# A change to a kernel

A Trainium2 kernel in raw Bass. Each change is traced through the code before it is run; then its result is given, and at the end why.

## The inputs

From the reference program:

~~~python
D_MODEL = 1024
BATCH = 1
SEQ = 1024
DEPTH = 1
DEC_BATCH = 8
DEC_SEQ = 8
PAST_LEN = 256
PAGE_SIZE = 128
BRANCH_W = D_MODEL // 2
GLA_H = 4
GLA_DK = BRANCH_W // (2 * GLA_H)
GLA_DV = BRANCH_W // GLA_H
GLA_LR = 16
GLA_TAU = 16.0
GLA_CHUNK = 64
FOX_HD = 64
FOX_H = BRANCH_W // FOX_HD
FOX_QBLK = 128
CONV_D = BRANCH_W
CONV_W = 3
N_BRANCH = 3
N_EXPERTS = 16
N_GROUPS = 4
EXP_PER_GROUP = N_EXPERTS // N_GROUPS
TOP_K = 2
D_EXPERT = D_MODEL // 4
LN_EPS = 1e-5
DEEPNORM_ALPHA = (2 * DEPTH) ** 0.25
DEEPNORM_BETA = (8 * DEPTH) ** -0.25
IN_SPLITS = (
    ('gla_q', GLA_H * GLA_DK), ('gla_k', GLA_H * GLA_DK), ('gla_v', GLA_H * GLA_DV),
    ('gla_a', GLA_LR), ('gla_r', GLA_H * GLA_DV),
    ('fox_q', FOX_H * FOX_HD), ('fox_k', FOX_H * FOX_HD), ('fox_v', FOX_H * FOX_HD),
    ('fox_f', FOX_H),
    ('conv_b', CONV_D), ('conv_c', CONV_D), ('conv_h', CONV_D),
    ('gate', N_BRANCH * D_MODEL),
)
D_IN = sum(n for _, n in IN_SPLITS)
~~~

The reference program's inputs, by name, type and shape:

~~~text
x_prompt: float32 [1, 1024, 1024]
x_sample: float32 [8, 8, 1024]
cache_fox_k: float32 [1, 20, 128, 8, 64]
cache_fox_v: float32 [1, 20, 128, 8, 64]
cache_fox_logf: float32 [1, 20, 128, 8]
state_gla: float32 [1, 8, 4, 64, 128]
state_conv: float32 [1, 8, 2, 512]
page_table: int32 [8, 2]
w_in: float32 [1, 1024, 7704]
w_gla_a2: float32 [1, 16, 256]
b_gla_a: float32 [1, 256]
gla_norm_g: float32 [1, 512]
b_fox_f: float32 [1, 8]
conv_w: float32 [1, 3, 512]
w_branch: float32 [1, 3, 512, 1024]
w_out: float32 [1, 1024, 1024]
ln1_g: float32 [1, 1024]
ln1_b: float32 [1, 1024]
w_router: float32 [1024, 16]
b_router: float32 [16]
w_e_gate: float32 [1, 16, 1024, 256]
w_e_up: float32 [1, 16, 1024, 256]
w_e_down: float32 [1, 16, 256, 1024]
ln2_g: float32 [1, 1024]
ln2_b: float32 [1, 1024]
~~~

## The kernel

This version passes the check below. Parts that the changes do not touch are left out, as marked.

~~~python
from contextlib import ExitStack
import concourse.bass as bass
import numpy as np
from concourse import mybir
F32 = mybir.dt.float32
F32R = mybir.dt.float32r
I32 = mybir.dt.int32
U32 = mybir.dt.uint32
BF16 = mybir.dt.bfloat16
ALU = mybir.AluOpType
ACT = mybir.ActivationFunctionType
X = mybir.AxisListType.X
D = 1024
KC = D // 128
SEQ = 1024
DB, DT = 8, 8
TOK = SEQ + DB * DT
BW = 512
H_GLA, DK, DV = 4, 64, 128
LR = 16
H_FOX, HD = 8, 64
CHUNK = 64
PAGE = 128
NPAGE = 2
# ... lines 25 to 28 left out
NT = 9
# ... lines 30 to 35 left out
    def __init__(self, eng, sem, start=0):
        self.eng, self.sem, self.n = eng, sem, start
# ... lines 38 to 44 left out
    last = [n for n in nums if n + 1 not in nums]
# ... lines 46 to 56 left out
SLAB = 3 * KC * 128
def weight_views(sh, blocks, chunks):
    two = [part[:, :].rearrange("p (r b k n) -> p r b k n", r=2, b=blocks, k=chunks) for part in (sh.slab_hi, sh.slab_lo)]
    return sh.slab_raw[:, :].rearrange("p (b k n) -> p b k n", b=blocks, k=chunks), two[0], two[1]
# ... lines 61 to 69 left out
def stage_front(nc, sh):
    NCH = SEQ // CHUNK
    RW, RH, RO = 2, 4, 4
    W1, WH = KC * 128, RH * KC * 128
# ... lines 74 to 112 left out
    with ExitStack() as ctx:
        def sb(name, shape, dt=F32):
            return ctx.enter_context(nc.sbuf_tensor("fr_" + name, shape, dt))
        def sem(name):
            return sh.sem("fr_" + name)
# ... lines 118 to 124 stand in the diff
        rest = [wide[:, 4 * NT * DV + TOK * i:4 * NT * DV + TOK * i + TOK] for i in range(5)]
        rs, q, kin, kend = rest[0:2], rest[2], rest[3], rest[4]
        kez_s = kend[0:64, 0:DB * 128].rearrange("p (b n) -> p b n", b=DB)
        T = sb("T", [128, 3, TOK])
# ... lines 129 to 135 stand in the diff
        c_run, c_neg = z, a
        u_s = u[:, SEQ + 2:TOK + 18].rearrange("p (b s) -> p b s", b=DB)
        y_s = y[:, SEQ:TOK].rearrange("p (b s) -> p b s", b=DB)
        qz = sb("qz", [128, 9 * 64])
        kT = sb("kT", [128, 2, 128])
        att, att_s = sb("att", [128, 2, 2, 128]), sb("att_s", [64, 2, 64])
        mask, mask_s = sb("mask", [128, 128], I32), sb("mask_s", [64, 64], I32)
        decay, row_b = sb("decay", [128, NCH + DB]), sb("row_b", [64, DB])
        b_end = sb("b_end", [128, NCH + DB])
# ... lines 145 to 150 left out
        (const, pool_s, cleared, x_tr, x_head, x_tail, w_head, w_tail, unit_mm, s_out, b2_mm, b2_free,
         c_in, act_s, dve_s, sp_ready, lf_ready, c_ready, lf_out, z_ready, b_ready, e12, e3, e4,
         k_ready, q_ready, att_mm, att_ready, kt_out, ds_mm, s_ready, o_mm, o_out, dss_mm, s0_new, kes_ready,
         sg_ready, ss_ready, root_ready, on_ready, oh_ready, ol_ready, st_ready) = (sem(n) for n in (
# ... lines 155 to 157 left out
             "kt_out", "ds_mm", "s_ready", "o_mm", "o_out", "dss_mm", "s0_new", "kes_ready", "sg_ready",
             "ss_ready", "root_ready", "on_ready", "oh_ready", "ol_ready", "st_ready"))
        c_st, sm_st, state_in, gla_st, state_st = (sh.dma_sem("fr_" + n) for n in ("c_st", "sm_st", "state_in", "gla_st", "state_st"))
        o_st = [sh.dma_sem(f"fr_o_st{i}") for i in range(RO)]
        x_in, w_in = ([sem(f"{n}{i}") for i in range(m)] for n, m in (("x_in", NT), ("w_in", RW)))
# ... lines 163 to 165 left out
        sh.front = Shared()
        sh.front.x_in = x_in
        sh.front.units, sh.front.chunks, sh.front.bank2 = (unit_mm, len(units)), (ol_ready, len(chunk)), (b2_free, len(bank2))
        sh.front.unit_free = [(unit_free[i], len(range(i, len(units), 2))) for i in range(2)]
        sh.front.o_st = [(o_st[r], 32 * (len(chunk) // RO)) for r in range(RO)]
        sh.front.gla_st, sh.front.c_st, sh.front.s0_new, sh.front.o_out = (gla_st, 16 * 8), (c_st, 32), (s0_new, 8), (o_out, 2 * NT)
# ... lines 172 to 174 left out
                return sh.ps[0:128 if g < 8 else 64, n % 2, 0:256]
            return sh.ps[:, n % 2, 0:GROUPS[g][1]]
        def freed(eng, kind, i, g):
            n = first_unit[kind, i] + g
# ... lines 179 to 184 stand in the diff
            ch(eng.memset(sh.ident[:, :], 0.0))
            ch(eng.affine_select(out=sh.ident[:, :], in_=sh.ident[:, :], compare_op=ALU.not_equal,
                                 fill=1.0, base=0, pattern=[[-1, 128]], channel_multiplier=1))
            eng.memset(w_raw[:, 0], 0.0).then_inc(cleared, 1)
# ... lines 189 to 211 left out
            for buf in (att[:, :, :, :], att_s[:, :, :], qz[:, :], ss[:, :], S[:, :, :]):
# ... lines 213 to 224 left out
            eng.dma_start(sh.c_dram[1], c_neg).then_inc(c_st, 16)
            eng.wait_ge(lf_out, 1)
            eng.dma_start(sh.prompt_fox_logf[0, 0].rearrange("(t p) h -> p t h", p=128), lf_tm[:, 0:8, :]).then_inc(sm_st, 16)
# ... lines 228 to 247 stand in the diff
                        store_conv(2 * p + 1, i - 3)
            eng.wait_ge(b2_free, bank2["st", 3, 0] + 1)
            eng.dma_start(sh.prompt_conv[0, 0], st_tm[0:2, :]).then_inc(state_st, 16)
            eng.dma_start(sh.sample_conv[0].rearrange("b j c -> (b j) c"), st_tm[2:NS, :]).then_inc(state_st, 16)
            eng.wait_ge(state_st, 32)
            eng.wait_ge(gla_st, 16 * 8)
# ... lines 254 to 256 left out
        def _(eng):
# ... lines 258 to 262 left out
            def load_block(n):
                if n >= RW:
                    eng.wait_ge(w_tail, n - RW + 1)
                eng.dma_start(w_raw[:, n % RW], sh.w_in[0, :, blocks[n]:blocks[n] + 128].rearrange("(k p) n -> p k n", p=128)
                              ).then_inc(w_in[n % RW], 16)
# ... lines 268 to 270 left out
            for col, at, n in ((FF, 0, H_FOX), (GA, 32, LR)):
                eng.dma_start(w_raw[:, 0, :, at:at + n], sh.w_in[0, :, col:col + n].rearrange("(k p) n -> p k n", p=128)
# ... lines 273 to 287 left out
        def _(eng):
            def work(n, k0, k1):
# ... lines 290 to 301 left out
                elif kind == "v":
                    b, m = place_of(block_of[kind, i]), 128 if g < 8 else 64
                    for k in range(k0, k1):
                        for j, (x, w) in enumerate(((sh.xh, w_hi), (sh.xl, w_hi), (sh.xh, w_lo))):
                            mm = eng.matmul(out, x[:, k, 128 * g:128 * g + m], w[:, b:b + 2, k, :],
                                            start=(k == 0 and j == 0), stop=(k == KC - 1 and j == 2), skip_group_check=True)
                else:
                    b, (t0, tn) = place_of(block_of[kind, i]), GROUPS[g]
                    for k in range(k0, k1):
                        for j, (w, x) in enumerate(((w_hi, sh.xh), (w_hi, sh.xl), (w_lo, sh.xh))):
                            mm = eng.matmul(out, w[:, b, k, :], x[:, k, t0:t0 + tn],
                                            start=(k == 0 and j == 0), stop=(k == KC - 1 and j == 2), skip_group_check=True)
# ... lines 314 to 353 left out
            def transpose_out(p, i):
# ... lines 355 to 358 left out
                    n = 128 if t < 8 else 64
                    mm = eng.transpose(sh.ps[:, 2, 128 * (t % 4):128 * (t % 4) + n], v[0:n, p, t, 128 * h:128 * h + 128],
                                       sh.ident[0:n, 0:n])
# ... lines 362 to 374 stand in the diff
                if t >= 1:
# ... lines 376 to 406 stand in the diff
                    eng.wait_ge(kes_ready, p + 1)
                    eng.wait_ge(s_ready, s_count(p, NCH))
# ... lines 409 to 416 stand in the diff
                for t in ts:
                    transpose_x(t)
                eng.wait_ge(x_tail, 6 * (g + 1))
# ... lines 420 to 429 left out
            for p in range(2):
# ... lines 431 to 445 left out
                for b2 in range(4):
                    new_sample_state(p, b2)
                    fill(p, 3 * NT + b2)
# ... lines 449 to 464 left out
        def _(eng):
            def head(n):
# ... lines 467 to 472 left out
                eng.wait_ge(w_in[n % RW], 16 * (n // RW + 1) + (16 if n % RW == 0 else 0))
                eng.activation(w_hi[:, place_of(n)], w_raw[:, n % RW], ACT.Copy).then_inc(w_head, 1)
            def x_heads(e0, e1):
                for e in range(e0, e1):
# ... lines 477 to 479 left out
                    eng.activation(sh.xh[:, 4 * half:4 * half + 4, 128 * t:128 * t + n],
                                   sh.ps[:, 2 + e % 6, :].rearrange("p (k n) -> p k n", k=4)[:, :, 0:n],
                                   ACT.Copy).then_inc(x_head, 1)
            def place(n):
# ... lines 484 to 488 left out
                if kind == "s":
                    if g == 0:
                        eng.wait_ge(c_in, 96)
                    eng.activation(gaT[:, t0:t0 + tn], bank[32:48, :], ACT.Copy).then_inc(s_out, 1)
# ... lines 493 to 500 left out
                elif kind == "v":
                    eng.activation(v[0:128 if g < 8 else 64, i, g, :], bank, ACT.Copy).then_inc(free, 1)
# ... lines 503 to 507 left out
                elif kind == "c":
# ... lines 509 to 511 left out
                    eng.activation(c_sb[i][:, t0:t0 + tn], bank, ACT.Copy).then_inc(free, 1)
# ... lines 513 to 518 left out
            def out_head(c, src):
                if c >= RO:
                    eng.wait_ge(o_st[c % RO], 32 * (c // RO))
                eng.activation(oh[:, c % RO, 0:src.shape[1]], src, ACT.Copy).then_inc(oh_ready, 1)
            def serve(p, slot):
                for n in finished(p, slot):
                    place(n)
            def copy_state(c):
                eng.wait_ge(b2_mm, bank2["st", c, 0] + 1)
                eng.activation(st_tm[:, 128 * c:128 * c + 128], sh.ps[0:NS, 2, 0:128], ACT.Copy).then_inc(b2_free, 1)
# ... lines 529 to 540 stand in the diff
                out_head(chunk["o", p, i], rs[i // 3][:, t0:t0 + tn])
            def first(kind, i):
                return first_unit[kind, i]
            ch = Chain(eng, act_s)
            def magnitude(p):
                if p == 1:
                    eng.wait_ge(gla_st, 64)
# ... lines 548 to 590 left out
            for p in range(2):
# ... lines 592 to 597 left out
                for b2 in range(4):
                    serve(p, 3 * NT + b2)
# ... lines 600 to 627 left out
        def _(eng):
            ch = Chain(eng, dve_s)
            def tail(n):
# ... lines 631 to 635 left out
                eng.tensor_tensor(w_lo[:, place_of(n)], w_raw[:, n % RW], f32(w_hi[:, place_of(n)]), ALU.subtract).then_inc(w_tail, 1)
            def x_tails(e0, e1):
                for e in range(e0, e1):
                    t, half = divmod(e, 2)
                    n = 128 if t < 8 else 64
                    at = (slice(None), slice(4 * half, 4 * half + 4), slice(128 * t, 128 * t + n))
                    eng.wait_ge(x_head, e + 1)
                    eng.tensor_tensor(sh.xl[at], sh.ps[:, 2 + e % 6, :].rearrange("p (k n) -> p k n", k=4)[:, :, 0:n],
                                      f32(sh.xh[at]), ALU.subtract).then_inc(x_tail, 1)
            def place(n, between=None):
# ... lines 646 to 649 left out
                    eng.wait_ge(unit_mm, n + 1)
                if kind == "k":
                    eng.wait_ge(e12, 2 * i + 2)
                    eng.wait_ge(e4, i + 1)
                    if i == 0 and g == 0:
                        eng.wait_ge(c_st, 32)
                    if i == 1 and g == 0:
                        eng.wait_ge(o_mm, NT)
                        eng.wait_ge(dss_mm, 4)
                    eng.tensor_tensor(kin[:, t0:t0 + tn], bank, T[:, 2, t0:t0 + tn], ALU.mult)
                    eng.tensor_tensor(kend[:, t0:t0 + tn], bank, T[:, 0, t0:t0 + tn], ALU.mult).then_inc(free, 1)
                    if g == 2:
                        for m in range(3):
                            freed(eng, "k", i, m)
                        eng.sem_inc(k_ready, 1)
                elif kind == "q":
                    eng.scalar_tensor_tensor(out=q[:, t0:t0 + tn], in0=bank, scalar=DK ** -0.5, in1=T[:, 1, t0:t0 + tn],
                                             op0=ALU.mult, op1=ALU.mult).then_inc(free, 1)
                    if g == 2:
# ... lines 669 to 672 left out
                        else:
                            eng.wait_ge(gla_st, 32)
                            ch(eng.memset(S[:, 0, :], 0.0))
                        eng.sem_inc(s_ready, 1)
                        eng.tensor_copy(qz[:, :].rearrange("p (b s) -> p b s", s=72)[:, :, 0:DT],
# ... lines 678 to 704 left out
            def convolve(c, between):
# ... lines 706 to 710 left out
                for j in (1, 2):
                    eng.scalar_tensor_tensor(out=y[:, 0:SEQ], in0=u[:, j:j + SEQ], scalar=tap[j], in1=y[:, 0:SEQ],
                                             op0=ALU.mult, op1=ALU.add)
                    ch(eng.scalar_tensor_tensor(out=y_s, in0=u_s[:, :, j:j + DT], scalar=tap[j], in1=y_s,
                                                op0=ALU.mult, op1=ALU.add))
# ... lines 716 to 729 left out
            def log_decay(p):
# ... lines 731 to 733 left out
                eng.tensor_tensor_scan(T[:, 0, :], again[:, :], T[:, 2, :], 0.0, ALU.mult, ALU.add).then_inc(b_ready, 1)
            def to_chunk_end(p):
                eng.wait_ge(e12, 2 * p + 2)
                ch(eng.tensor_copy(decay[:, 0:NCH], T[:, 1, CHUNK - 1:SEQ:CHUNK]))
                ch(eng.tensor_copy(decay[:, NCH:], T[:, 1, SEQ + DT - 1:TOK:DT]))
                ch(eng.tensor_copy(b_end[:, 0:NCH], T[:, 0, CHUNK - 1:SEQ:CHUNK]))
                ch(eng.tensor_copy(b_end[:, NCH:], T[:, 0, SEQ + DT - 1:TOK:DT]))
                bp = T[:, 0, 0:SEQ].rearrange("p (c s) -> p c s", s=CHUNK)
                bs = T[:, 0, SEQ:TOK].rearrange("p (c s) -> p c s", s=DT)
                ch(eng.tensor_tensor(bp, bp, b_end[:, 0:NCH].unsqueeze(2).broadcast_to([128, NCH, CHUNK]), ALU.subtract))
                eng.tensor_tensor(bs, bs, b_end[:, NCH:].unsqueeze(2).broadcast_to([128, DB, DT]),
                                  ALU.subtract).then_inc(e3, 1)
            def small_sums():
# ... lines 747 to 749 left out
                ch(eng.tensor_tensor_scan(c_run[:, 0:SEQ], again[0:H_FOX, 1:2].broadcast_to([H_FOX, SEQ]), logf[:, 0:SEQ], 0.0,
                                          ALU.mult, ALU.add))
                eng.tensor_tensor_scan(c_run[:, SEQ:TOK], again[0:H_FOX, SEQ:TOK], logf[:, SEQ:TOK], 0.0, ALU.mult,
                                       ALU.add).then_inc(c_ready, 1)
# ... lines 754 to 761 left out
            def place_k(p, t):
                n = 128 if t < 8 else 64
                eng.wait_ge(b2_mm, bank2["k", p, t] + 1)
                if t < 8:
# ... lines 766 to 769 left out
                    eng.tensor_copy(kT[:, t % 2, :], sh.ps[:, 2, 0:128]).then_inc(b2_free, 1)
                    eng.wait_ge(b2_free, bank2["k", p, t] + 1)
                    eng.sem_inc(kt_out, 1)
                else:
                    for b in range(DB):
                        last = eng.tensor_scalar(kez_s[:, b, :], sh.ps[0:64, 2, 0:128], row_b[:, b:b + 1], None, ALU.mult)
# ... lines 776 to 778 left out
                    eng.sem_inc(kt_out, 1)
            def mask_scores(p, t):
                i = NT * p + t
                eng.wait_ge(att_mm, i + 1)
                if t < 8:
                    if t >= 2:
                        eng.wait_ge(o_mm, i - 1)
                    eng.copy_predicated(att[:, t % 2, :, :], mask[:, :].unsqueeze(1).broadcast_to([128, 2, 128]), sh.ps[:, 3:5, 0:128]).then_inc(att_ready, 1)
                else:
                    eng.copy_predicated(att_s[:, :, :], mask_s[:, :].unsqueeze(1).broadcast_to([64, 2, 64]), sh.ps[0:64, 3:5, 0:64]).then_inc(att_ready, 1)
            def carry(p, t):
                i = NT * p + t
                eng.wait_ge(ds_mm, 8 * p + t + 1)
                for c in range(2):
                    m = 2 * t + c
                    eng.wait_ge(s_ready, s_count(p, m))
                    if m >= 3 and c == 1:
# ... lines 796 to 805 stand in the diff
                eng.wait_ge(dss_mm, 4 * p + b2 + 1)
# ... lines 807 to 816 stand in the diff
                eng.tensor_scalar(ss[:, :], ss[:, :], 1.0 / DV, EPS, ALU.mult, ALU.add).then_inc(ss_ready, 1)
                eng.wait_ge(root_ready, p + 1)
                ch(eng.reciprocal(rstd[:, :], ss[:, :]))
                ov = v[:, p].rearrange("p t (h n) -> p (t h) n", h=2)
                eng.tensor_tensor(ov[:, 0:16], ov[:, 0:16], rstd[:, 0:16].unsqueeze(2).broadcast_to([128, 16, DV]), ALU.mult)
                eng.tensor_tensor(ov[0:64, 16:18], ov[0:64, 16:18], rstd[0:64, 16:18].unsqueeze(2).broadcast_to([64, 2, DV]),
                                  ALU.mult).then_inc(on_ready, 1)
            def gate_out(p, i):
# ... lines 825 to 827 left out
                at = rs[h][:, t0:t0 + tn]
                eng.scalar_tensor_tensor(out=at, in0=sh.ps[:, 2, 0:tn], scalar=gnorm[:, 2 * p + h:2 * p + h + 1], in1=at,
# ... lines 830 to 855 left out
            for p in range(2):
# ... lines 857 to 867 left out
                for b2 in range(4):
                    if b2 != 1 or not in_taps:
                        carry_sample(p, b2)
                    serve(p, 3 * NT + b2, lambda: carry_sample(p, 1))
# ... lines 872 to 896 left out
def head_fox(sh, eng, n):
    w_raw = sh.slab_raw[:, 0:2 * D].rearrange("p (b k n) -> p b k n", b=2, k=KC)
    w_hi = sh.slab_hi[:, 0:4 * D].rearrange("p (b k n) -> p b k n", b=4, k=KC)
    eng.wait_ge(sh.fox_w_in[n % 2], 16 * (n // 2 + 1))
    eng.activation(w_hi[:, n % 4], w_raw[:, n % 2], ACT.Copy).then_inc(sh.fox_head, 1)
def tail_fox(sh, eng, n):
    w_raw = sh.slab_raw[:, 0:2 * D].rearrange("p (b k n) -> p b k n", b=2, k=KC)
# ... lines 904 to 906 left out
def stage_fox(nc, sh):
    RW, RH = 2, 4
# ... lines 909 to 911 left out
    with ExitStack() as ctx:
        def sb(name, shape, dt=F32):
            return ctx.enter_context(nc.sbuf_tensor("fx_" + name, shape, dt))
        def sem(name):
            return sh.sem("fx_" + name)
        W1, WH = KC * 128, RH * KC * 128
        w_raw = sh.slab_raw[:, 0:RW * W1].rearrange("p (b k n) -> p b k n", b=RW, k=KC)
        w_hi, w_lo = (part[:, 0:WH].rearrange("p (b k n) -> p b k n", b=RH, k=KC) for part in (sh.slab_hi, sh.slab_lo))
        kT = sh.slab_raw[:, RW * W1:RW * W1 + 768].rearrange("p (b n) -> p b n", b=2)
# ... lines 921 to 940 left out
        sh.fox = Shared()
        sh.fox.pv_done, sh.fox.oT_lo, sh.fox.v_st, sh.fox.k_st = (
            (pv_done, 2 * NQ), (oT_lo, NQ), (v_st, 32), (k_st, 32 * 4))
        sh.fox.o_st = [(o_st[i], 32 * (NQ // 2)) for i in range(2)]
# ... lines 945 to 959 left out
        def last(table, Q, h=None):
# ... lines 961 to 1013 left out
        def _(eng):
            eng.dma_start(sh.pages[:, :], sh.page_table.rearrange("b p -> (b p)").unsqueeze(0)).then_inc(pages_in, 16)
            for n in range(RW, NBLK):
                eng.wait_ge(w_tail, n - RW + 1)
# ... lines 1018 to 1024 left out
        def _(eng):
            def open_unit(n):
                if n < kq_unit(1, 0, 0):
                    if n >= 4:
                        eng.wait_ge(unit_free, n - 3)
                    elif n == 0:
                        eng.wait_ge(*sh.front.s0_new)
                        eng.wait_ge(*sh.front.o_out)
# ... lines 1033 to 1047 left out
            def project(p, m, g, k0, k1):
# ... lines 1049 to 1055 left out
                for k in range(k0, k1):
                    for j, (w, x) in enumerate(((w_hi, sh.xh), (w_hi, sh.xl), (w_lo, sh.xh))):
                        mm = eng.matmul(out, w[:, b % RH, k, :], x[:, k, t0:t0 + tn],
                                        start=(k == 0 and j == 0), stop=(k == KC - 1 and j == 2), skip_group_check=True)
# ... lines 1060 to 1075 left out
            def transpose_keys(p, g):
# ... lines 1077 to 1080 left out
                for i in range(3):
                    m = 128 if 3 * g + i < 8 else 64
                    mm = eng.transpose(sh.ps[0:m, 5 + C % 2, 128 * i:128 * i + 128],
                                       kT[:, g % 2, 128 * i:128 * i + m], sh.ident[:, :])
                mm.then_inc(p_tr, 1)
            def scores(Q):
                p, qt = divmod(Q, 8)
                eng.wait_ge(tails, 6 * p + 3 + (qt // 3 if Q else 2) + 1)
                at = slice(128 * qt, 128 * qt + 128)
                for c in range(n_chunk(Q)):
# ... lines 1091 to 1095 left out
                    for j, (qq, kk) in enumerate(((qh, kh), (qh, kl), (ql, kh))):
                        for h in range(2):
                            r = slice(64 * h, 64 * h + 64)
                            mm = eng.matmul(sh.ps[:, s_bank(Q, h, c), 0:n], qq[r, at], kk[r, p % 2, k0:k0 + n],
                                            start=(j == 0), stop=(j == 2 and not diag), skip_group_check=True)
                    if diag:
                        for h in range(2):
                            mm = eng.matmul(sh.ps[:, s_bank(Q, h, c), n - 128:n], ident16[:, :], mpos[:, :], start=False,
                                            stop=True, skip_group_check=True)
# ... lines 1105 to 1150 left out
        def _(eng):
# ... lines 1152 to 1156 left out
            def place_values(half, t):
# ... lines 1158 to 1161 left out
                eng.activation(out, sh.ps[0:m, unit_bank(n), 0:256], ACT.Copy).then_inc(unit_free, 1)
            def copy_out(p, m, g):
# ... lines 1164 to 1170 left out
                eng.activation(kT[:, i % 2, 0:tn], sh.ps[:, unit_bank(n), 0:tn], ACT.Copy).then_inc(unit_free, 1)
                return kT[:, i % 2, :]
            def place_keys(p, g):
# ... lines 1174 to 1180 left out
                eng.activation(kh[:, p % 2, t0:t0 + pn], raw[:, 0:pn], ACT.Copy).then_inc(k_head, 1)
                if g == 2:
                    eng.activation(sh.kTs[:, p, :], raw[:, pn:tn], ACT.Copy)
            def place_queries(p, g):
# ... lines 1185 to 1197 left out
                eng.activation(qh[:, t0:t0 + pn], raw[:, 0:pn], ACT.Copy, scale=-HD ** -0.5).then_inc(q_head, 1)
# ... lines 1199 to 1210 left out
            def store_key_tiles(p, g):
# ... lines 1212 to 1215 left out
                if g < 2:
                    eng.activation(k_tm[:, 3 * g:3 * g + 3, :], sh.ps[:, 5 + C % 2, 0:384].rearrange("p (t n) -> p t n", t=3),
                                   ACT.Copy).then_inc(pt_out, 1)
                else:
                    eng.activation(k_tm[:, 6:8, :], sh.ps[:, 5 + C % 2, 0:256].rearrange("p (t n) -> p t n", t=2), ACT.Copy)
                    eng.activation(k_tm[0:64, 8, :], sh.ps[0:64, 5 + C % 2, 256:384], ACT.Copy).then_inc(pt_out, 1)
# ... lines 1222 to 1227 left out
            def place_probs(Q, h):
                if Q >= 1:
                    eng.wait_ge(pv_done, 2 * (Q - 1) + h + 1)
                for c in range(n_chunk(Q)):
# ... lines 1232 to 1234 left out
                    eng.activation(PT[:, h, 4 * c:4 * c + nt, :].rearrange("p t n -> p (t n)"),
                                   sh.ps[:, 5 + C % 2, 0:128 * nt], ACT.Copy).then_inc(pt_out, 1)
            def out_head(Q):
# ... lines 1238 to 1240 left out
                eng.activation(oh[:, Q % 2, :], oT, ACT.Copy).then_inc(oT_hi, 1)
# ... lines 1242 to 1253 left out
            eng.wait_ge(*sh.front.gla_st)
# ... lines 1255 to 1388 left out
def head_gates(sh, eng, n):
# ... lines 1390 to 1392 left out
    eng.activation(hi[:, n % 2, :, ks], raw[:, :, ks], ACT.Copy, scale=gate_scale(n)).then_inc(sh.g_head, 1)
# ... lines 1394 to 1397 left out
    eng.scalar_tensor_tensor(out=lo[:, n % 2, :, ks], in0=raw[:, :, ks], scalar=gate_scale(n), in1=f32(hi[:, n % 2, :, ks]),
                             op0=ALU.mult, op1=ALU.subtract).then_inc(sh.g_split, 1)
def head_half(sh, eng, c):
    raw, hi, _lo = weight_views(sh, 2, 12)
    eng.wait_ge(sh.g_loaded, 64)
    eng.activation(hi[:, 1, c, 0:8], raw[:, c, 0:8], ACT.Copy).then_inc(sh.half_head, 1)
# ... lines 1404 to 1417 left out
def out_m_heads(sh, eng, t, ks=slice(0, KC)):
    at = slice(128 * t, min(128 * t + 128, TOK))
    eng.activation(sh.xh[:, ks, at], sh.m[:, ks, at], ACT.Copy).then_inc(sh.m_head, 1)
def out_m_tails(sh, eng, t, ks=slice(0, KC), part=1):
    at = slice(128 * t, min(128 * t + 128, TOK))
    eng.wait_ge(sh.m_head, m_count(t, part))
    eng.tensor_tensor(sh.xl[:, ks, at], sh.m[:, ks, at], f32(sh.xh[:, ks, at]), ALU.subtract).then_inc(sh.m_tail, 1)
def stage_gates(nc, sh):
# ... lines 1426 to 1433 left out
    with ExitStack() as ctx:
        def sb(name, shape, dt=F32):
            return ctx.enter_context(nc.sbuf_tensor("gt_" + name, shape, dt))
# ... lines 1437 to 1453 left out
        late = [sh.m[:, fb, :] for fb in range(8)]
        after, ones = late[5][:, 0:128], late[5][:, 128:256]
        bias = late[5][0:SEL, 768:768 + KN]
        P = late[6][:, 0:2 * KN].rearrange("p (b n) -> p b n", b=2)
        qz = late[7][:, 0:1024].rearrange("p (c j b s n) -> p c j b s n", c=4, j=2, b=4, s=2)
        def KT(i):
            at = SLAB + 2 * SLAB * (i % DB // 4) + 12 * 128 * (i % 4) + 8 * 128
# ... lines 1461 to 1466 left out
        sh.gates = Shared()
        gate_mm, sg_ready = sh.gate_mm, sh.sg_ready
        (o_in, br_mm, mul_done, m_done) = (sem(n) for n in ("o_in", "br_mm", "mul_done", "m_done"))
        sh.gates.br_mm, sh.gates.m_done = (br_mm, 3 * UJ), (m_done, 3 * UJ)
# ... lines 1471 to 1478 left out
        def page(eng, i):
            g, b = divmod(i, DB)
            at = b * NPAGE + g
# ... lines 1482 to 1573 left out
        def _(eng):
# ... lines 1575 to 1612 left out
            def decay():
# ... lines 1614 to 1619 left out
                eng.matmul(out[:, 128:256], logf[1], after[:, :], start=True, stop=True,
                           skip_group_check=True).then_inc(past_mm, 1)
            def row_scores(p):
# ... lines 1623 to 1627 left out
                eng.matmul(out, sel[:, p, :], bias[:, :], start=False, stop=True, skip_group_check=True).then_inc(s_mm, 1)
# ... lines 1629 to 1638 left out
            def weigh_values(p):
                cc = slice(128 * p, 128 * p + 128)
# ... lines 1641 to 1644 left out
                eng.matmul(sh.ps[:, s_bank(p), 0:128], PTn[:, p % 2, :], sh.vs[:, cc], start=True, stop=False,
                           skip_group_check=True)
# ... lines 1647 to 1733 left out
        def _(eng):
# ... lines 1735 to 1743 left out
            def place_keys(i):
# ... lines 1745 to 1749 left out
                eng.activation(KT(i).rearrange("p c n -> p (c n)"), sh.ps[:, 0, :], ACT.Copy).then_inc(k_out, 1)
# ... lines 1751 to 1756 left out
            def place_probs(p):
# ... lines 1758 to 1760 left out
                eng.activation(PT[:, p % 2, :, 0, :, 0, :], probs(0), ACT.Copy).then_inc(pt_out, 1)
# ... lines 1762 to 1811 left out
            for j in (1, 2):
                for s in range(4):
# ... lines 1814 to 1821 left out
                    elif s == 2:
                        eng.wait_ge(br_mm, UJ * j + 6 * s + 6)
                        eng.wait_ge(sh.pre_in, 16)
                        eng.activation(sh.slab_hi[:, 0:SLAB], sh.slab_raw[:, :], ACT.Copy).then_inc(sh.pre_head, 1)
# ... lines 1826 to 1832 left out
        def _(eng):
# ... lines 1834 to 1859 left out
            def multiply(v):
# ... lines 1861 to 1863 left out
                eng.scalar_tensor_tensor(out=sh.m[:, fb, t0:t0 + tn], in0=sh.m[:, fb, t0:t0 + tn], scalar=1.0,
                                         in1=sh.ps[:, branch_bank(v), 0:tn], op0=ALU.add, op1=ALU.mult).then_inc(m_done, 1)
            def accumulate(j, v):
# ... lines 1867 to 1872 left out
                eng.tensor_tensor(sh.m[:, fb, t0:t0 + tn], sh.m[:, fb, t0:t0 + tn], sg[:, v % 4, 0:tn],
                                  ALU.add).then_inc(m_done, 1)
# ... lines 1875 to 1961 left out
    ch(eng.reduce_max(best, value, axis=X))
    if n == 1:
        ch(eng.scalar_tensor_tensor(out=out, in0=value, scalar=best, in1=desc, op0=ALU.is_equal, op1=ALU.mult))
# ... lines 1965 to 1969 left out
def pick_two(sh, eng, ch, c, ts):
# ... lines 1971 to 1974 left out
    at = 0
# ... lines 1976 to 1984 left out
    ch(eng.scalar_tensor_tensor(out=pm, in0=sh.oh1[:, ts, :], scalar=-4.0, in1=pm, op0=ALU.mult, op1=ALU.add))
    first_max(sh, eng, ch, c, ts, pm, sh.v2[:, ts], sh.oh2[:, ts, :], NE)
def stage_out(nc, sh):
    TB = 3
    with ExitStack() as ctx:
        def sb(name, shape, dt=F32):
            return ctx.enter_context(nc.sbuf_tensor("wo_" + name, shape, dt))
# ... lines 1992 to 2014 left out
        sh.early.desc = sb("desc", [128, NE])
        stored = [sh.dma_sem(f"wo_stored{i}") for i in range(TB)]
        sh.rows_stored = [(stored[i], stores_done(NT // TB, i)) for i in range(TB)]
# ... lines 2018 to 2128 left out
        def _(eng):
            def x1T_copy(t):
                if t == 0:
                    eng.wait_ge(w_tail, KC - TB)
                for half in range(2):
# ... lines 2134 to 2136 left out
                    eng.activation(x1T[:, 4 * half:4 * half + 4, :],
                                   sh.ps[:, 6 + half, :].rearrange("p (k n) -> p k n", k=4), ACT.Copy).then_inc(x1T_out, 1)
# ... lines 2139 to 2144 left out
            for k in range(TB, KC):
                eng.wait_ge(w_in[k - TB], 16 + 16)
                eng.activation(w_hi[k], w_raw[:, k - TB, :], ACT.Copy).then_inc(w_head, 1)
# ... lines 2148 to 2176 left out
        def _(eng):
            ch = Chain(eng, dve_s)
            def logits(t):
                eng.wait_ge(lg_mm, t + 1)
                eng.tensor_tensor(sh.lg[:, t, :], sh.ps[:, 6, 0:NE], brb[:, :], ALU.add).then_inc(lg_out, 1)
            def residual(t):
                eng.wait_ge(mix_mm, t + 1)
                eng.wait_ge(x_in[t % 2], 16 * (t // 2 + 1) if t < 8 else 16 * 6)
                eng.scalar_tensor_tensor(out=x[:, t % 2, :], in0=x[:, t % 2, :], scalar=ALPHA,
                                         in1=sh.ps[:, 2 * (t % TB):2 * (t % TB) + 2, :].rearrange("p a n -> p (a n)"),
                                         op0=ALU.mult, op1=ALU.add).then_inc(r_ready, 1)
# ... lines 2188 to 2191 left out
                eng.tensor_scalar(mv[:, 1:2], mv[:, 1:2], EPS, None, ALU.add).then_inc(var_ready, 1)
            def last_residual():
# ... lines 2194 to 2205 left out
                eng.tensor_scalar(mv[:, 1:2], mv[:, 1:2], EPS, None, ALU.add).then_inc(var_ready, 1)
            def last_normalise():
                t = NT - 1
                for half in range(2):
# ... lines 2210 to 2218 left out
                    eng.scalar_tensor_tensor(out=x1[:, t % TB, cols], in0=x[:, t % 2, cols], scalar=rstd, in1=bb[:, cols],
                                             op0=ALU.mult, op1=ALU.add).then_inc(last_x1, 1)
                eng.wait_ge(last_x1, 2)
                eng.sem_inc(x1_ready, 1)
            def normalise(t):
# ... lines 2224 to 2230 left out
                eng.scalar_tensor_tensor(out=x1[:, t % TB, :], in0=x[:, t % 2, :], scalar=rstd, in1=bb[:, :],
                                         op0=ALU.mult, op1=ALU.add).then_inc(x1_ready, 1)
# ... lines 2233 to 2271 left out
def routing(nc, sh, ctx, mo):
    def sb(name, shape, dt=F32):
        return ctx.enter_context(nc.sbuf_tensor("rt_" + name, shape, dt))
    def sem(name):
        return ctx.enter_context(nc.semaphore("rt_" + name))
# ... lines 2277 to 2280 left out
    last = slice(NT - 1, NT)
# ... lines 2282 to 2290 left out
    before_, ones = sb("before", [128, 128]), sb("ones", [128, 128])
# ... lines 2292 to 2298 left out
    late = mo.y[:, :, :].rearrange("p a n -> p (a n)")
# ... lines 2300 to 2305 left out
    class Parts:
# ... lines 2307 to 2346 left out
        def choose(eng):
# ... lines 2348 to 2406 left out
            eng.tensor_scalar(mo.after[:, :], incl[0:1, :], 1.0, None, ALU.add).then_inc(mo.plan_ready, 1)
# ... lines 2408 to 2414 left out
def stage_experts(nc, sh):
    with ExitStack() as ctx:
        def sb(name, shape, dt=F32):
            return ctx.enter_context(nc.sbuf_tensor("mo_" + name, shape, dt))
        def sem(name):
            return ctx.enter_context(nc.semaphore("mo_" + name))
# ... lines 2421 to 2432 left out
        mo.eid, mo.after = sb("eid", [128, 1], I32), sb("after", [1, NE], I32)
# ... lines 2434 to 2509 left out
        def _(eng):
# ... lines 2511 to 2516 left out
            def add_rows(i):
# ... lines 2518 to 2520 left out
                eng.indirect_dma_start(out=sh.acc_dram[:, :],
                                       out_offset=bass.IndirectOffsetOnAxis(ap=mo.slot_idx[:, i:i + 1], axis=0),
                                       in_=y[:, i % RY, :], in_offset=None, compute_op=ALU.add).then_inc(y_st[i % RY], 16)
# ... lines 2524 to 2628 left out
        def _(eng):
            def head_in(i, m, buf, sem):
# ... lines 2631 to 2635 left out
                eng.activation(hi_gu[:, i % 2, :, m, :], from_raw(buf, side, KC), ACT.Copy).then_inc(sem, 1)
            def head_down(i):
# ... lines 2638 to 2642 left out
                eng.activation(hi_d[:, :, :], from_raw(raw_d, side, 2), ACT.Copy).then_inc(head_d, 1)
            def last_head_down():
# ... lines 2645 to 2649 left out
                for f in range(2):
                    eng.activation(hi_d[:, f, :], from_raw(raw_d, side, 2)[:, f, :], ACT.Copy).then_inc(head_part, 1)
            def x_heads(i):
                if i >= 2:
                    eng.wait_ge(gu_mm, i - 1)
                for half in range(2):
                    eng.wait_ge(x_tr, 2 * i + half + 1)
                    eng.activation(xh[:, i % 2, 4 * half:4 * half + 4, :],
                                   sh.ps[:, half, :].rearrange("p (k n) -> p k n", k=4), ACT.Copy).then_inc(x_head, 1)
# ... lines 2659 to 2663 left out
            def h_head(i):
# ... lines 2665 to 2667 left out
                eng.activation(hh[:, :, :], sh.ps[:, 4, 0:256].rearrange("p (f n) -> p f n", f=2), ACT.Copy).then_inc(hh_ready, 1)
            def y_copy(i, halves=range(2)):
                if i >= RY:
                    eng.wait_ge(y_st[i % RY], 16 * (i // RY))
                for half in halves:
                    eng.wait_ge(y_mm, 2 * i + half + 1)
                    eng.activation(y[:, i % RY, 512 * half:512 * half + 512], sh.ps[:, 5 + half, :],
                                   ACT.Copy).then_inc(y_out, 1)
# ... lines 2676 to 2707 left out
            for t in range(NT):
# ... lines 2709 to 2712 left out
                eng.activation(negmean[:, c], total_of[:, c], ACT.Copy, scale=-1.0 / D).then_inc(mean_ready, 1)
# ... lines 2714 to 2718 left out
        def _(eng):
# ... lines 2720 to 2787 left out
            def normalise(t):
# ... lines 2789 to 2795 left out
                eng.scalar_tensor_tensor(out=total(t), in0=y[:, t % 2, :], scalar=rstd[:, c], in1=bb,
                                         op0=ALU.mult, op1=ALU.add).then_inc(o_ready, 1)
# ... lines 2798 to 2803 left out
def build(nc, ins, outs, upto=99):
    sh = Shared()
    sh.x_prompt = ins["x_prompt"]
    sh.x_sample = ins["x_sample"]
    sh.cache_fox_k = ins["cache_fox_k"]
    sh.cache_fox_v = ins["cache_fox_v"]
    sh.cache_fox_logf = ins["cache_fox_logf"]
    sh.state_gla = ins["state_gla"]
    sh.state_conv = ins["state_conv"]
    sh.page_table = ins["page_table"]
    sh.w_in = ins["w_in"]
    sh.w_gla_a2 = ins["w_gla_a2"]
    sh.b_gla_a = ins["b_gla_a"]
    sh.gla_norm_g = ins["gla_norm_g"]
    sh.b_fox_f = ins["b_fox_f"]
    sh.conv_w = ins["conv_w"]
    sh.w_branch = ins["w_branch"]
    sh.w_out = ins["w_out"]
    sh.ln1_g = ins["ln1_g"]
    sh.ln1_b = ins["ln1_b"]
    sh.w_router = ins["w_router"]
    sh.b_router = ins["b_router"]
    sh.w_e_gate = ins["w_e_gate"]
    sh.w_e_up = ins["w_e_up"]
    sh.w_e_down = ins["w_e_down"]
    sh.ln2_g = ins["ln2_g"]
    sh.ln2_b = ins["ln2_b"]
    sh.y_prompt = outs["y_prompt"]
    sh.y_sample = outs["y_sample"]
    sh.prompt_fox_k = outs["prompt_fox_k"]
    sh.prompt_fox_v = outs["prompt_fox_v"]
    sh.prompt_fox_logf = outs["prompt_fox_logf"]
    sh.prompt_gla = outs["prompt_gla"]
    sh.prompt_conv = outs["prompt_conv"]
    sh.sample_fox_k = outs["sample_fox_k"]
    sh.sample_fox_v = outs["sample_fox_v"]
    sh.sample_fox_logf = outs["sample_fox_logf"]
    sh.sample_gla = outs["sample_gla"]
    sh.sample_conv = outs["sample_conv"]
    sh.oT_hi = nc.dram_tensor("oT_hi", [3, BW, TOK], F32, kind="Internal").ap()
    sh.oT_lo = nc.dram_tensor("oT_lo", [3, BW, TOK], F32, kind="Internal").ap()
    sh.x1_dram = nc.dram_tensor("x1_dram", [128 + TOK, D], F32, kind="Internal").ap()
    sh.acc_dram = nc.dram_tensor("acc_dram", [128 + TOK, D], F32, kind="Internal").ap()
    sh.c_dram = nc.dram_tensor("c_dram", [4, H_FOX, TOK], F32, kind="Internal").ap()
    with ExitStack() as ctx:
        def sb(name, shape, dt=F32):
            return ctx.enter_context(nc.sbuf_tensor(name, shape, dt))
# ... lines 2851 to 2854 left out
        sh.sem = sem
        sh.dma_sem = lambda name: ctx.enter_context(nc.semaphore(name))
        sh.ps = ctx.enter_context(nc.psum_tensor("ps", [128, 8, 512], F32))
        sh.ident = sb("ident", [128, 128])
        sh.fox_w_in = [sem("fox_w_in0"), sem("fox_w_in1")]
        sh.fox_head, sh.fox_tail = sem("fox_head"), sem("fox_tail")
        sh.gate_mm, sh.sg_ready = sem("gate_mm"), sem("sg_ready")
        sh.half_head, sh.half_tail = sem("half_head"), sem("half_tail")
        sh.g_loaded, sh.g_head, sh.g_split = sem("g_loaded"), sem("g_head"), sem("g_split")
        sh.pre_in, sh.pre_head, sh.pre_tail = sem("pre_in"), sem("pre_head"), sem("pre_tail")
        sh.m_head, sh.m_tail = sem("m_head"), sem("m_tail")
        sh.lg = sb("lg", [128, NT, NE])
        sh.oh1, sh.oh2 = sh.ps[:, 0, 0:NT * NE].rearrange("p (t e) -> p t e", e=NE), sh.lg
        sh.v1, sh.v2 = (sh.ps[:, 0, NT * (NE + i):NT * (NE + i) + NT] for i in range(2))
        with ExitStack() as dense, nc.Block() as sh.block:
# ... lines 2870 to 2873 left out
            sh.slab_raw = dense.enter_context(nc.sbuf_tensor("slab_raw", [128, SLAB], F32))
# ... lines 2875 to 2888 left out
            dense.enter_context(nc.sbuf_tensor("m_space", [128, KC, TOK], F32))
# ... lines 2890 to 2920 left out
~~~

## The check

Each version is built for the chip and then run in the instruction-level simulator with its race detector on. The run must end, and the outputs must be finite and agree with the reference within bounds. A version can fail by a data race, a semaphore race, a deadlock, NaN or inf, wrong values, a read of memory that it has not written, or a refusal by the build. The simulator fills memory that was never written with NaN and refuses most reads of bytes that still belong to an earlier tile.

## Change 1, to the kernel above

~~~diff
--- before.py
+++ after.py
@@ -118,7 +118,7 @@
         w_raw = sh.slab_raw[:, 0:RW * W1].rearrange("p (b k n) -> p b k n", b=RW, k=KC)
         w_hi, w_lo = (part[:, 0:WH].rearrange("p (b k n) -> p b k n", b=RH, k=KC) for part in (sh.slab_hi, sh.slab_lo))
         oh, ol = (part[:, WH:WH + RO * 512].rearrange("p (b n) -> p b n", b=RO) for part in (sh.slab_hi, sh.slab_lo))
-        S = sh.slab_raw[:, RW * W1:RW * W1 + 4 * 2 * DV].rearrange("p (b n) -> p b n", b=4)
+        S = sh.slab_raw[:, RW * W1:RW * W1 + 4 * DV].rearrange("p (b n) -> p b n", b=4)
         wide = sb("wide", [128, 4 * NT * DV + 5 * TOK])
         x_tm = wide[:, 0:NT * D].rearrange("p (t n) -> p t n", t=NT)
         v = wide[:, 0:4 * NT * DV].rearrange("p (b t n) -> p b t n", b=2, t=NT)
@@ -129,7 +129,7 @@
         sg = T[:, 0, 0:768].rearrange("p (b n) -> p b n", b=2)
         rows = T[0:19, 1, 0:BW]
         late = T[:, 1:3, :].rearrange("p a n -> p (a n)")
-        S0 = late[:, 0:DB * 2 * DV].rearrange("p (b n) -> p b n", b=DB)
+        S0 = late[:, 0:DB * DV].rearrange("p (b n) -> p b n", b=DB)
         c_sb = [T[:, 0, :], q, T[:, 0, :], q]
         y, u = sb("y", [128, TOK]), sb("u", [128, TOK + 18])
         z, logf, a = kend[0:H_FOX, :], y[0:H_FOX, :], u[0:H_FOX, 0:TOK]
@@ -179,6 +179,10 @@
             eng.wait_ge(unit_free[n % 2], n // 2 + 1)
         def s_count(p, m):
             return (NCH + 1) * p + m + 1
+        def out_bank(n, h):
+            return sh.ps[0:n, 5 + 2 * h, 256:256 + DV]
+        def half(i):
+            return slice(64 * i, 64 * i + 64)
         @block.gpsimd
         def _(eng):
             ch = Chain(eng, const)
@@ -228,20 +232,19 @@
             eng.dma_start(sh.sample_fox_logf[0].rearrange("b t h -> (b t) h"), lf_tm[0:64, 8, :]).then_inc(sm_st, 16)
             for p in range(2):
                 eng.wait_ge(q_ready, p + 1)
-                ch(eng.memset(S0, 0.0))
                 for h in range(2):
-                    eng.dma_start(S0[64 * h:64 * h + 64, :, 128 * h:128 * h + 128],
+                    eng.dma_start(S0[64 * h:64 * h + 64],
                                   sh.state_gla[0, :, 2 * p + h].rearrange("b k v -> k b v")).then_inc(state_in, 16)
                 eng.wait_ge(s_ready, s_count(p, NCH))
                 for h in range(2):
                     eng.dma_start(sh.prompt_gla[0, 0, 2 * p + h],
-                                  S[64 * h:64 * h + 64, NCH % 4, 128 * h:128 * h + 128]).then_inc(gla_st, 16)
+                                  S[64 * h:64 * h + 64, NCH % 4, :]).then_inc(gla_st, 16)
                 for g in range(3):
                     store_conv(2 * p, g)
                 eng.wait_ge(s0_new, 4 * (p + 1))
                 for h in range(2):
                     eng.dma_start(sh.sample_gla[0, :, 2 * p + h].rearrange("b k v -> k b v"),
-                                  S0[64 * h:64 * h + 64, :, 128 * h:128 * h + 128]).then_inc(gla_st, 16)
+                                  S0[64 * h:64 * h + 64]).then_inc(gla_st, 16)
                 for i in range(6):
                     store_gla(p, i)
                     if i >= 3:
@@ -362,13 +365,13 @@
                 mm.then_inc(b2_mm, 1)
             def attend(p, t):
                 n, i = 128 if t < 8 else 64, NT * p + t
-                tok = slice(128 * t, 128 * t + n)
                 if i >= 1:
                     eng.wait_ge(att_ready, i)
-                for h in range(2):
-                    r = slice(64 * h, 64 * h + 64)
-                    mm = eng.matmul(sh.ps[0:n, 3 + h, 0:n], kin[r, tok], q[r, tok], start=True, stop=True,
-                                    skip_group_check=True)
+                for c in range(n // 64):
+                    tok = slice(128 * t + 64 * c, 128 * t + 64 * c + 64)
+                    for h in range(2):
+                        mm = eng.matmul(sh.ps[half(c), 3 + h, half(c)], kin[half(h), tok], q[half(h), tok], start=True,
+                                        stop=True, skip_group_check=True)
                 mm.then_inc(att_mm, 1)
             def new_state(p, t):
                 eng.wait_ge(kt_out, NT * p + t + 1)
@@ -376,31 +379,36 @@
                     eng.wait_ge(s_ready, s_count(p, 2 * t))
                 elif p == 1:
                     eng.wait_ge(s0_new, 4)
+                if NT * p + t >= 1:
+                    eng.wait_ge(o_out, NT * p + t)
                 for c in range(2):
-                    r = slice(64 * c, 64 * c + 64)
-                    mm = eng.matmul(sh.ps[:, 5 + c, 0:256], kT[r, t % 2, :], v[r, p, t, :], start=True, stop=True,
-                                    skip_group_check=True)
+                    for h in range(2):
+                        mm = eng.matmul(sh.ps[half(h), 5 + c, 0:DV], kT[half(c), t % 2, half(h)],
+                                        v[half(c), p, t, 128 * h:128 * h + 128], start=True, stop=True,
+                                        skip_group_check=True)
                 mm.then_inc(ds_mm, 1)
             def outputs(p, t):
                 n, i = 128 if t < 8 else 64, NT * p + t
-                out = sh.ps[0:n, 7, 0:256]
                 if i >= 1:
                     eng.wait_ge(o_out, i)
                 eng.wait_ge(att_ready, i + 1)
+                eng.wait_ge(s_ready, s_count(p, 2 * t + 1 if t < 8 else NCH))
                 for h in range(2):
                     a_ = att[:, t % 2, h, :] if t < 8 else att_s[:, h, :]
-                    eng.matmul(out[:, 128 * h:128 * h + 128], a_, v[0:n, p, t, 128 * h:128 * h + 128],
-                               start=(h == 0), stop=False, skip_group_check=True)
+                    eng.matmul(out_bank(n, h), a_, v[0:n, p, t, 128 * h:128 * h + 128], start=True, stop=False,
+                               skip_group_check=True)
                 if t < 8:
                     for c in range(2):
-                        eng.wait_ge(s_ready, s_count(p, 2 * t + c))
-                        mm = eng.matmul(out[64 * c:64 * c + 64, :], q[:, 128 * t + 64 * c:128 * t + 64 * c + 64],
-                                        S[:, (2 * t + c) % 4, :], start=False, stop=True, skip_group_check=True)
+                        at = 128 * t + 64 * c
+                        for h in range(2):
+                            mm = eng.matmul(out_bank(n, h)[half(c), :], q[half(h), at:at + 64],
+                                            S[half(h), (2 * t + c) % 4, :], start=False, stop=True, skip_group_check=True)
                 else:
                     eng.wait_ge(state_in, 32 * (p + 1))
                     for b in range(DB):
-                        mm = eng.matmul(out, qz[:, 64 * b:64 * b + 64], S0[:, b, :], start=False, stop=(b == DB - 1),
-                                        skip_group_check=True)
+                        for h in range(2):
+                            mm = eng.matmul(out_bank(n, h), qz[half(h), 64 * b:64 * b + 64], S0[half(h), b, :], start=False,
+                                            stop=(b == DB - 1), skip_group_check=True)
                 mm.then_inc(o_mm, 1)
             def new_sample_state(p, b2):
                 if b2 == 0:
@@ -409,8 +417,10 @@
                 else:
                     eng.wait_ge(s0_new, 4 * p + b2)
                 for e in range(2):
-                    mm = eng.matmul(sh.ps[:, 5 + e, 0:256], kez_s[:, 2 * b2 + e, :], v[0:64, p, NT - 1, :], start=True,
-                                    stop=True, skip_group_check=True)
+                    for h in range(2):
+                        mm = eng.matmul(sh.ps[half(h), 5 + e, 0:DV], kez_s[:, 2 * b2 + e, half(h)],
+                                        v[0:64, p, NT - 1, 128 * h:128 * h + 128], start=True, stop=True,
+                                        skip_group_check=True)
                 mm.then_inc(dss_mm, 1)
             eng.wait_ge(const, 2)
             for g, ts in enumerate((range(4), range(4, NT), ())):
@@ -529,12 +539,13 @@
             def copy_out(p, t):
                 n, i = 128 if t < 8 else 64, NT * p + t
                 eng.wait_ge(o_mm, i + 1)
+                if t == NT - 1:
+                    eng.wait_ge(s0_new, 4 * (p + 1))
                 for h in range(2):
-                    eng.activation(sh.ps[0:n, 7, 256 + 128 * h:384 + 128 * h], sh.ps[0:n, 7, 128 * h:128 * h + 128], ACT.Square,
+                    eng.activation(sh.ps[0:n, 5 + 2 * h, 384:512], out_bank(n, h), ACT.Square,
                                    accum_out=ss[0:n, 2 * t + h:2 * t + h + 1])
-                if t == NT - 1:
-                    eng.wait_ge(dss_mm, 4 * (p + 1))
-                eng.activation(v[0:n, p, t, :], sh.ps[0:n, 7, 0:256], ACT.Copy).then_inc(o_out, 1)
+                eng.activation(v[0:n, p, t, 0:128], out_bank(n, 0), ACT.Copy)
+                eng.activation(v[0:n, p, t, 128:256], out_bank(n, 1), ACT.Copy).then_inc(o_out, 1)
             def gla_head(p, i):
                 t0, tn = WINDOWS[i % 3]
                 eng.wait_ge(b2_free, bank2["o", p, i] + 1)
@@ -796,10 +807,8 @@
                         eng.wait_ge(o_mm, i)
                     new, old = S[:, (m + 1) % 4], S[:, m % 4]
                     d = decay[:, m:m + 1]
-                    eng.scalar_tensor_tensor(out=new[0:64, 0:128], in0=old[0:64, 0:128], scalar=d[0:64],
-                                             in1=sh.ps[0:64, 5 + c, 0:128], op0=ALU.mult, op1=ALU.add)
-                    eng.scalar_tensor_tensor(out=new[64:128, 128:256], in0=old[64:128, 128:256], scalar=d[64:128],
-                                             in1=sh.ps[64:128, 5 + c, 128:256], op0=ALU.mult, op1=ALU.add).then_inc(s_ready, 1)
+                    eng.scalar_tensor_tensor(out=new, in0=old, scalar=d, in1=sh.ps[:, 5 + c, 0:DV], op0=ALU.mult,
+                                             op1=ALU.add).then_inc(s_ready, 1)
             def carry_sample(p, b2):
                 if b2 == 0:
                     eng.wait_ge(o_mm, NT * (p + 1))
@@ -807,10 +816,8 @@
                 for e in range(2):
                     b = 2 * b2 + e
                     d = decay[:, NCH + b:NCH + b + 1]
-                    for h in range(2):
-                        r, cc = slice(64 * h, 64 * h + 64), slice(128 * h, 128 * h + 128)
-                        last = eng.scalar_tensor_tensor(out=S0[r, b, cc], in0=S0[r, b, cc], scalar=d[r],
-                                                        in1=sh.ps[r, 5 + e, cc], op0=ALU.mult, op1=ALU.add)
+                    last = eng.scalar_tensor_tensor(out=S0[:, b, :], in0=S0[:, b, :], scalar=d, in1=sh.ps[:, 5 + e, 0:DV],
+                                                    op0=ALU.mult, op1=ALU.add)
                 last.then_inc(s0_new, 1)
             def normalise(p):
                 eng.wait_ge(o_out, NT * (p + 1))
~~~

### Trace

**Step 1. The hunks in order.**
- `S` shrinks from 4×256 to 4×128 columns. `S0` shrinks from 8×256 to 8×128 columns of `late`.
- New helpers are `out_bank(n, h)`, which is bank 5 or 7, columns 256:384, and `half(i)`.
- Pool: the `S0` memset goes. Loads and stores use `S0[64*h:64*h+64]` and `S[..., NCH % 4, :]`.
- `attend`: 64×64 blocks in banks 3 and 4.
- `new_state`: head h goes to partitions `half(h)` of bank 5+c, with a new wait on `o_out`.
- `outputs`: banks 5 and 7, with the `s_ready` wait moved to the front.
- `new_sample_state`: the same packing in banks 5 and 6.
- `copy_out`: waits `s0_new` instead of `dss_mm`; Squares go to columns 384:512, and there are two Copies.
- `carry` and `carry_sample`: one 128-partition instruction per state.

**Step 2. Sizes and names.** `late` has 2·1088 = 2176 columns and `S0` takes 1024, all in row 1 of `T`. `S` takes 512 columns instead of 1024. Both shrink inside old ranges. `half` is also a local in `x_heads` and `x_tails`; those bindings stay inside those functions. The body of `transpose_x` is left out.

**Step 3. Does removing the memset leave NaN in `S0` or `S`?** The two loads write partitions 0:64 and 64:128 over all 8×128 columns, so every byte of `S0` has a writer. The reader waits `state_in` ≥ 32(p+1), the full count of both. For p=0 `S` is in Pool's clear list, and for p=1 `memset(S[:, 0, :])` covers slot 0. The memset had also put Pool's chained `pool_s` increments there, but the tensor queue's visible wait is `const, 2`, satisfied by the earlier `const` increments. Overwriting `S0` for p=1 needs the p=0 stores finished: `magnitude(1)` waits `gla_st` 64, which is 4 stores × 16, before the decays that lead to `q_ready` 2. No unwritten byte is read.

**Step 4. `attend`.** At t=0 the matmuls write (partitions 0:64, columns 0:64) and (64:128, 64:128) of banks 3 and 4. `copy_predicated` still spans 128×128. Are the off-diagonal blocks initialised? `x_heads` read `ps[:, 2 + e % 6, :]`, and e=1 and e=2 with n=128 cover all 512 columns of banks 3 and 4, so stale finite values sit there. Does the mask take them? Its building lines are left out. `outputs` adds state 2t+c separately for each 64-token chunk, so cross-chunk scores in the passing version would have been counted twice; its mask must be zero there. `att` was cleared beforehand. At t=8 there is one 64×64 block, as before. Bank 3 sees only row tile 0 and bank 4 only row tile 64, so different row tiles do not share a bank.

**Step 5. `new_state` against its neighbours.** Contraction is over the tokens of chunk c: `kT[half(c), ..., half(h)]` with `v[half(c), ...]`, both starting at 64c. Output lands in partitions 64h of bank 5+c. Value: k of head h times v of head h, exactly the old diagonal block. Bank 5 now also holds head 0's output. At t=0, p=0 there is no `o_out` wait and no earlier output. At t=4, p=0 it waits `o_out` 4, so `copy_out` 0..3 have finished reading bank 5; `s_ready` `s_count(0, 8)` = 9 covers both carries of t=3. At p=1, t=0 it waits `s0_new` 4 and `o_out` 9.

**Step 6. `outputs`, bits and banks.** `s_count(p, 2t+1)` is reached when carry c=0 has read bank 5. Carry c=1 reads bank 6, while `outputs` writes 5 and 7. At t=8 the wait is `s_count(p, 16)`, so all carries are done. `start=True` clears the bits of bank 5, including the ds columns; that data stays and each ds group was a single matmul. No `new_state` is issued inside the function, so the group's bits survive to the `start=False` matmuls on columns 256:384. States 2t and 2t+1 are both present. Slot 2t is next overwritten by carry(t+1), c=1, after `o_mm` ≥ i of that trip.

**Step 7. Row tiles in `outputs`.** For t<8 a 128-row matmul is followed by 64-row ones; bank 5 then sees rows 0:64 only and bank 7 rows 64:128 only. At t=8, `att_s` for h=1 uses rows 0:64 into bank 7, and `qz[half(1)]` uses rows 64:128 into bank 7. Could these overlap? The Trainium skill's PSUM page states that two row tiles of one mode writing one bank × quadrant collide. Between them stands `qz[half(0)]`, on rows 0:64, the same rows as the `att_s` matmul, and TensorE matmuls start and complete in program order. The second writer starts behind a matmul that had to queue for those rows. The tail overlap is not excluded by any printed semaphore; this remains a residual risk, small because an intervening stream separates them.

**Step 8. Deadlock over the new waits.** `new_state(t)` needs `copy_out(t-1)`, hence `outputs(t-1)`, earlier on the tensor queue. `outputs(t)` needs carry(t), hence `new_state(t)` earlier. This fits the order new_state, outputs per t; the loop lines are left out, but three slots per t before `3 * NT + b2` suggest it. `copy_out(p, 8)` needs `carry_sample(p, 3)`, which needs `dss_mm` 4p+4. The old wait already needed that count, and `new_sample_state(3)` already waits `s0_new` 4p+3. Only the last VectorE carry is added, and it precedes `serve(p, 30)`. Its own waits do not name ScalarE. No cycle appears in printed lines.

**Step 9. `copy_out` and the sample state.** ScalarE reads and writes banks 5 and 7. The next `new_state` waits `o_out`. `new_sample_state(0)` comes after `outputs(8)`, which waited `o_out` for t=7, and `copy_out(8)` waits until all carries have read bank 5. `start=True` there leaves the finished sums in columns 256:384. `v[0:64, p, 8]` is overwritten only after `s0_new`, which implies `dss_mm`. Columns 384:512 have no reader. Both Copies are on ScalarE, a strict FIFO, and the second carries `o_out`. The fox stage's first unit waits both `s0_new` and `o_out`.

**Step 10. Operands of the carries.** `new`, `old`, `S0[:, b, :]` and the PSUM input are all [128, 128] from partition 0, and `d` is [128, 1]. One tensor comes from PSUM. Decay per partition is per key of its head, as before.

**Step 11. Weighing.** Values, initial contents and bank waits hold. The riskiest new access is head 0's output in bank 5 beside the state update; `eng.wait_ge(o_out, NT * p + t)` and the moved `s_ready` wait close it. What remains is the t=8 row-tile change in bank 7 and the unprinted queue order. The forecast is a pass.

Verdict before the run: it passes the check (chance of passing: 77 in 100).

### Result

The version failed with a data race.

~~~text
PsumBankConflict: PSUM bank conflict (core 0): PE WRITE(ps) and the earlier PE WRITE(ps) both use PSUM bank 7, partitions 0-31, and nothing orders them: the earlier instruction is PE instruction #1125 and engine PE is only synchronized with PE instructions through #1075. PSUM collision: two Tensor Engine matmuls from different row tiles (stationary operands at SBUF partitions 0 and 64, tiling mode 64x64) write the same PSUM bank quadrant (partitions 0-63 and 0-63) without ordering. The PE array runs different row tiles of one tiling mode concurrently; on trn2 this is NRT error 1004 (PSUM_COLLISION) at 4 or more fp32 columns per matmul and silently wrong sums at 1-2 columns.
Prior Instruction I-1546 :  PE Matmult out=[dt.float32@ps_set+3840:[[4096, 64], [1, 128]]] in=[dt.float32@fr_wide_set+2176:[[10048, 64], [1, 128]], dt.float32@fr_att_s_set+64:[[128, 64], [1, 64]]] start_tensor_calc=True stop_tensor_calc=False tile_size=(64, 64) tile_position=(0, 0) 
Current Instruction I-1549 :  PE Matmult out=[dt.float32@ps_set+3840:[[4096, 64], [1, 128]]] in=[dt.float32@fr_T_set+209984:[[3264, 64], [1, 128]], dt.float32@fr_qz_set+36864:[[576, 64], [1, 64]]] start_tensor_calc=False stop_tensor_calc=False tile_size=(64, 64) tile_position=(64, 0) 
~~~

## Trying a fix

Step 7 of the trace found this and left it as a residual risk. Prior I-1546 is the `att_s` matmul of head 1 at tile position (0, 0); current I-1549 is `qz[half(1)]` at (64, 0). Both write bank 7, and the intervening `qz[half(0)]` matmul orders neither for the check: PE is synchronized only through #1075.

~~~diff
--- before.py
+++ after.py
@@ -396,6 +396,6 @@
                 for h in range(2):
                     a_ = att[:, t % 2, h, :] if t < 8 else att_s[:, h, :]
-                    eng.matmul(out_bank(n, h), a_, v[0:n, p, t, 128 * h:128 * h + 128], start=True, stop=False,
-                               skip_group_check=True)
+                    mm = eng.matmul(out_bank(n, h), a_, v[0:n, p, t, 128 * h:128 * h + 128], start=True, stop=False,
+                                    skip_group_check=True)
                 if t < 8:
                     for c in range(2):
@@ -405,4 +405,6 @@
                                             S[half(h), (2 * t + c) % 4, :], start=False, stop=True, skip_group_check=True)
                 else:
+                    mm.then_inc(att_mm, 1)
+                    eng.wait_ge(att_mm, (NT + 1) * (p + 1))
                     eng.wait_ge(state_in, 32 * (p + 1))
                     for b in range(DB):
@@ -791,5 +793,5 @@
             def mask_scores(p, t):
                 i = NT * p + t
-                eng.wait_ge(att_mm, i + 1)
+                eng.wait_ge(att_mm, i + p + 1)
                 if t < 8:
                     if t >= 2:
~~~

The last `att_s` matmul now raises `att_mm` to 10 or 20, and the tensor queue waits for it before any `qz` matmul, so row tile 64 starts after row tile 0 has finished. `mask_scores` adds p for the extra count. `attend(1, 0)` cannot precede `outputs(0, 8)`, since `kin` waits `o_mm` at `NT`. The main risk is an `att_mm` wait in left-out lines whose count would now be one short. A later fault may also have been hidden. Chance of passing: 85 in 100.

The patched version passed the check.

The run confirms the order on `att_mm` and the recount in `mask_scores`; the patched version was not run on a chip. The patch cures the fault and keeps the packed `S`, `S0` and 64-row matmuls. It gives up the overlap at t=8 of the `att_s` matmuls with the first `qz` matmuls, those of head 0 in bank 5 included. The passing run reported no fault from an `att_mm` wait in left-out lines.

## Why change 1 failed

Row tiles of one tiling mode run concurrently and may not write one bank × quadrant together unless the second waits for the first; the message and the Trainium skill's PSUM page give the same rule. In the kernel before the change, the state matmul contracted all 128 rows of `qz[:, 64 * b:64 * b + 64]`, so it and the score matmul were not different row tiles of one mode.

A chip is exposed too: the message gives error 1004 for such overlaps at 4 or more fp32 columns, and these matmuls write 128. Whether this pair would overlap on silicon is not run.

The trace in hindsight. Step 7 named the exact pair, then let it go because `qz[half(0)]` lay between and matmuls "start and complete in program order". That order does not keep row tiles apart: the Trainium skill's TensorE page shows tiles overlapping, with starts about 4 ns apart. The step itself noted that no printed semaphore excluded the overlap; it should have closed as a fault. Its claim that the second writer stands behind a matmul that "had to queue for those rows" gives no wait on the first writer's completion. Step 11 then wrote that the "bank waits hold", which is false for bank 7 at t=8, named head 0's output in bank 5 as the riskiest access, and forecast a pass.

Step 3's 4 stores × 16 = 64 by `gla_st` holds. Step 4 settled the off-diagonal contents partly through an unseen mask; the passing run does not contradict it.

To carry over. When a change splits a 128-row contraction into 64-row halves, list for every PSUM bank × quadrant the start partition of each stationary operand that writes it; where different row tiles of one tiling mode both do, require a semaphore wait that follows the first matmul's completion, directly or through another engine, or an explicit drain of TensorE between them; program order is not enough.
